# A change to a kernel

A Trainium2 kernel in raw Bass. Each change is traced through the code before it is run; then its result is given, and at the end why.

## The inputs

From the reference program:

~~~python
D_MODEL = 1024
BATCH = 1
SEQ = 512
DEPTH = 1
CHUNK = 64
MIX_WIDTH = D_MODEL
ATTN_WIDTH = MIX_WIDTH // 2
N_HEADS = 8
HEAD_DIM = ATTN_WIDTH // N_HEADS
POOL_WIDTH = MIX_WIDTH - ATTN_WIDTH
POOL_WINDOWS = (2, 4, 8, 16)
N_POOL_GROUPS = len(POOL_WINDOWS)
POOL_GROUP = POOL_WIDTH // N_POOL_GROUPS
IN_WIDTH = 3 * ATTN_WIDTH + N_HEADS + POOL_WIDTH
D_FF = -(-(8 * D_MODEL) // (3 * 256)) * 256
Q_BLOCK = 128
EPS = 1e-6
DEPTH_2 = 2
ROPE_THETA = 500000.0
NORM_EPS = 1e-6
N_MIXERS = 2
DA_HEADS = 8
DA_HEAD_DIM = D_MODEL // (2 * DA_HEADS)
DA_ROT = DA_HEAD_DIM // 4
MLA_HEADS = 16
MLA_Q_RANK = 384
MLA_KV_RANK = 256
MLA_NOPE = 64
MLA_ROPE = 32
MLA_V = 64
FFN_HIDDEN = 2816
CONV_WIDTH = 3
N_DA_LAYERS = (DEPTH_2 + N_MIXERS - 1) // N_MIXERS
N_MLA_LAYERS = DEPTH_2 // N_MIXERS
_drawn_inputs = setup_inputs
def setup_inputs(seed=0):
    out = dict(first_inputs(seed))
    for name, value in second_inputs(seed + 1).items():
        if name != "x":
            out[name + "_2"] = value
    return out
def setup_inputs(seed=0):
    import zlib
    import numpy as np
    out = dict(_drawn_inputs(seed))
    spreads = {}
    factors = {'attn_norm_g_2': 4.182,
     'ffn_norm_g_2': 6.633,
     'da_lam_q1_2': 8.0,
     'da_subln_g_2': 7.915,
     'mla_q_norm_g_2': 21.463,
     'mla_kv_norm_g_2': 23.728,
     'ffn_conv_b_2': 6.418,
     'final_norm_g_2': 32.286}
    for name, (base, spread) in spreads.items():
        noise = np.random.default_rng([zlib.crc32(name.encode()), seed]).standard_normal(out[name].shape)
        drawn = base * np.exp(spread * noise) if base else spread * noise
        out[name] = __import__('jax').numpy.asarray(drawn.astype(out[name].dtype))
    for name, factor in factors.items():
        out[name] = (out[name] * factor).astype(out[name].dtype)
    return out
~~~

## The kernel

This version passes the check below. Parts that the changes do not touch are left out, as marked.

~~~python
from contextlib import ExitStack
import concourse.bass as bass
from concourse import mybir
P = 128
S = 512
D = 1024
SLOT = 1024
FW = 528
EPS = 1e-6
PARTS = (range(0, 4), range(4, 8), range(8, 11))
BIG = float(2.0 ** 100)
F32 = mybir.dt.float32
# ... lines 13 to 16 left out
C_ID, C_MA, C_MC, C_IH, C_ONE = 0, 128, 256, 384, 576
# ... lines 18 to 27 left out
NT, NFS, NB, NRAW, NSP = 36, 9, 8, 2, 3
STN = 8
WAIT = "wait"
SIGNALS = {
    "load": {}, "tri_load": {}, "bf_load": {}, "lam_load": {}, "fin_load": {}, "out_store": {},
    "whi": {"act": 1}, "wlo": {"dve": 1}, "hi": {"act": 1}, "lo": {"dve": 1},
    "gemm_f": {"pe": 1}, "gemm_t": {"pe": 1}, "mix": {"pe": 1}, "add": {"dve": 1},
    "warm": {"pe": 1}, "x_turn": {"pe": 1}, "x_copy_a": {"act": 1}, "x_copy_v": {"dve": 1},
    "vec": {"pe": 1, "act": 1}, "cvec": {"pe": 1, "act": 1}, "consts": {"act": 1}, "blank": {"pool": 1},
# ... lines 37 to 43 stand in the diff
    "value_two": {"pe": 1}, "o_rest": {"dve": 1}, "o_both": {"dve": 1},
    "z_inverse": {"dve": 1}, "o_low": {"act": 1}, "o_sum": {"dve": 1}, "z_wide": {"pool": 1}, "spread": {"pe": 1},
    "o_sq": {"act": 1}, "o_copy": {"act": 1}, "o_scale": {"dve": 1},
    "gate_in": {"dve": 2}, "gate_exp": {"act": 2}, "gate_log": {"dve": 2}, "gate_zero": {"pool": 1}, "gate_sum": {"pe": 1},
    "gate_rows": {"dve": 2},
# ... lines 49 to 55 stand in the diff
class Step:
    def __init__(self, kind, fields):
        self.kind = kind
        for name, value in fields.items():
            object.__setattr__(self, name, value)
class Group:
    done = turned = two = False
    gated = True
    heads = 8
class Slot:
    def __init__(self, i):
        self.i, self.free, self.ready = i, [], []
class Ring:
    def __init__(self, n):
        self.fr = [Slot(i) for i in range(n)]
    def get(self):
        s = self.fr.pop(0)
        s.ready = []
        return s
    def put(self, s, *done):
        s.free = list(done)
        self.fr.append(s)
# ... lines 78 to 80 left out
    def wait_ge(self, sem, count):
        if self.past.get(id(sem), 0) < count:
            self.past[id(sem)] = count
            self.e.wait_ge(sem, count)
def counts(items):
    out = []
    for x in items:
        if isinstance(x, list):
            out += counts(x)
        elif x is not None:
            out.append(x)
    return out
LAG = {"pe": 100.0, "act": 40.0, "dve": 40.0, "pool": 120.0}
# ... lines 94 to 100 left out
def takes(kind, eng, f):
    def mm(n):
        return max(110.0, n / 2.26)
    def act(n, cols=0):
        return 170.0 + 93.0 * cols + 0.83 * n
    def dve(n):
        return 150.0 + 1.04 * n
# ... lines 108 to 113 stand in the diff
            return 3 * len(f["xs"]) * mm(f["width"])
        if kind == "mix":
            return 3 * mm(512)
# ... lines 117 to 129 left out
    if eng == "act":
        if kind in ("hi", "square"):
            return act(width_of(f["src"]), 0 if isinstance(f["scale"], float) else 1)
        if kind == "exp":
            return act(width_of(f["src"]), 1) + 290
        if kind == "tok_lat":
# ... lines 136 to 142 stand in the diff
        if kind == "lo":
            n = width_of(f["src"])
            return dve(n) if f["scale"] is None else 1.45 * dve(n) if f["from_x"] else 1.1 * dve(n)
# ... lines 146 to 150 left out
            return 190.0 + 220 + 240 + 1.0 * width_of(f["p1"])
        if kind == "wlo":
# ... lines 153 to 159 stand in the diff
def build(nc, a, out):
    with ExitStack() as ctx:
# ... lines 162 to 165 left out
        XT = sb("XT", [P, 8, S], F32)
        RAW = sb("RAW", [P, NRAW, SLOT], F32)
        WH = sb("WH", [P, NSP, SLOT], F32R)
        WL = sb("WL", [P, NSP, SLOT], F32R)
        R = sb("R", [P, NT, S], F32R)
        KT = sb("KT", [P, 16, S], F32R)
        PT = sb("PT", [P, 2, 20 * P], F32R)
        FS = sb("FS", [P, NFS, FW], F32)
        TOKS = [sb(f"TOK{n}", [P, 4, 676], F32) for n in range(2)]
        TOK = TOKS[0]
        RC = sb("RC", [P, 448], F32R)
        CN = sb("CN", [P, C_END], F32)
        VEC = sb("VEC", [P, V_END], F32)
        SM = sb("SM", [P, 672], F32)
        BK = [ctx.enter_context(nc.psum_tensor(f"bk{i}", [P, S], F32)) for i in range(NB)]
        on = {f"{kind}_{eng}": sem(f"{kind}_{eng}") for kind, engs in SIGNALS.items() for eng in engs}
# ... lines 182 to 186 left out
        s_kpe = sem("s_kpe")
        IDN, ONES = CN[:, C_ID:C_ID + P], CN[:, C_ONE:C_ONE + P]
        MASK_C, MASK_H, UPPER, LOWER = RC[:, 0:P], RC[:, P:2 * P], RC[:, 320:448], RC[:, 256:384]
# ... lines 190 to 192 left out
        def emit(kind, **fields):
            for eng, n in SIGNALS[kind].items():
                name = f"{kind}_{eng}"
                fields[eng + "0"] = made.get(name, 0)
                made[name] = fields[eng + "0"] + n
                newest[eng] = fields[eng] = (on[name], made[name])
            steps.append(Step(kind, fields))
            return steps[-1]
        strands, ready_at, free_at, tiled = [], {}, dict.fromkeys(LAG, 0.0), [False]
        def at_time(done):
            return ready_at.get((id(done[0]), done[1]), 0.0)
        def begins(eng, after):
            return max([free_at[eng]] + [at_time(d) + LAG[eng] for d in after])
        def emit(kind, **fields):
            t = None
            for eng, n in SIGNALS[kind].items():
                name = f"{kind}_{eng}"
                fields[eng + "0"] = made.get(name, 0)
                made[name] = fields[eng + "0"] + n
                newest[eng] = fields[eng] = (on[name], made[name])
                if n:
                    t = max(t or 0.0, begins(eng, fields.get("after", ())))
                    t += takes(kind, eng, fields)
                    if eng == "pe" and (kind == "pair") != tiled[0]:
                        t += 195.0
                        tiled[0] = kind == "pair"
                    ready_at[id(on[name]), made[name]] = t
                    free_at[eng] = t - HIDDEN[eng]
            st = Step(kind, fields)
            steps.append(st)
            return st
        def step(kind, **fields):
            return kind, fields
# ... lines 226 to 234 left out
        def spawn(gen, rank=1):
            serial[0] += 1
            strands.append(Strand(gen, (rank, serial[0])))
            return strands[-1]
# ... lines 239 to 271 left out
        def bank(use="one"):
            while not banks.fr or taken[use] >= cap[use]:
                yield None
            taken[use] += 1
            b = banks.get()
            b.use = use
            return b
        def put_bank(b, *done):
            taken[b.use] -= 1
            banks.put(b, *done)
# ... lines 282 to 291 left out
        def fill(pair, n=0):
# ... lines 293 to 310 left out
        def halves(dst_h, dst_l, src, after, scale=None, free=(), from_x=False):
            hi = yield step("hi", dst=dst_h, src=src, scale=1.0 if scale is None else scale, after=counts([*after, *free]))
            lo = yield step("lo", dst=dst_l, src=src, high=dst_h, scale=scale, from_x=from_x, after=[hi.act])
            return lo.dve
        def split_pair(pair, src, after, scale=None, rows=slice(0, P), from_x=False):
# ... lines 316 to 319 left out
        chunks = []
        def chunk(nk, width, *pieces):
            chunks.append((nk, width, pieces))
        def wap(w, r0, nk, c0, cw):
            return w[r0:r0 + nk * P, c0:c0 + cw].rearrange("(t p) c -> p t c", p=P)
# ... lines 325 to 327 left out
        m_in, uq, ukv, m_o = a["mla_w_in_2"][0], a["mla_w_uq_2"][0], a["mla_w_ukv_2"][0], a["mla_w_o_2"][0]
# ... lines 329 to 348 left out
        def plan_ffn(part, pieces, down, kept=False):
# ... lines 350 to 368 left out
        for part in range(len(PARTS)):
# ... lines 370 to 373 left out
        for g in (0, 1, 2):
            plan_rows(da_o, g * 256, 2)
# ... lines 376 to 389 stand in the diff
            plan_rows(m_o, g * 256, 2)
        plan_last_rows(m_o, 768)
        for part in range(len(PARTS)):
            plan_ffn(part, ((up2[1], 0), (up2[1], 2816)), dn2[1], part == len(PARTS) - 1)
        landed, lands, w_split, w_low, w_used = [], {}, {}, {}, {}
        kept = len(chunks) - 2 * len(PARTS[-1])
        def home(n):
            m, j = chunks[n][0] * chunks[n][1], n - kept
            if j < 0:
                return WH[:, n % NSP, 0:m], WL[:, n % NSP, 0:m]
# ... lines 400 to 405 stand in the diff
            landed.append(raw_cnt[n % NRAW])
        at, wires = [0], [0.0]
        def coming(n, t):
            nk, width, _ = chunks[n]
# ... lines 410 to 427 left out
        def weights():
            n = at[0]
            at[0] += 1
            while n not in w_low:
                yield None
            return n, chunks[n][0], w_low[n].dve
        def newest_use():
            return w_used[at[0] - 1]
        def gemm_f(X, nk_total, nm, evict, m0=0):
# ... lines 437 to 452 left out
        def gemm_t(X, nk_total, width, evict):
            bk, k = [None] * 4, 0
            while k < nk_total:
                n, nk, split = yield from weights()
                xs = [X[k + j] for j in range(nk)]
                while any(x.ready is None for x in xs):
                    yield None
                for t in range(4):
                    if bk[t] is None:
                        bk[t] = yield from bank("gemm")
                    st = yield step("gemm_t", n=n, t=t, bank=bk[t].i, o=0, width=width, xs=[(x.h.i, x.l.i) for x in xs], start=k == 0,
                                    stop=k + nk == nk_total, after=counts([split, *[x.ready for x in xs], *(bk[t].free if k == 0 else [])]))
                    if t == 3:
                        w_used[n] = st.pe
                    if k + nk == nk_total:
                        spawn(evict(t, bk[t], st.pe))
                k += nk
        def root(x, n, inv_d, after):
            v = small(n)
            st = yield step("root_in", x=x, v=v, inv_d=inv_d, after=counts(after))
            return (yield from root_of(v, n, st.dve))
# ... lines 474 to 606 left out
        kfree = [[] for _ in range(16)]
        kready = [None] * 16
# ... lines 609 to 615 left out
        ready_at[id(s_raw[0]), landed[0]], ready_at[id(s_raw[1]), landed[1]] = 5700.0, 6400.0
# ... lines 617 to 677 left out
        def turn_heads(tok, c0, width, n, after, ups, put):
            b = yield from bank()
            st = yield step("heads", bank=b.i, tok=tok, c0=c0 + n * width, width=width, after=counts([b.free, after]))
            ups.append(st.pe)
            done = yield from put(n, BK[b.i], st.pe)
            put_bank(b, *done)
        def q_tiles(rows, Q):
            def put(n, bank, done):
                lo = yield from split_pair(Q[n], bank[0:rows, :], [done], rows=slice(0, rows))
                return [lo]
            return put
        def k_pair(base):
            def put(n, bank, done):
                i = base + 4 * n
                lo = yield from halves(KT[:, i, :], KT[:, i + 1, :], bank[:, :], [done], None, [kfree[i + x] for x in range(4)])
# ... lines 693 to 707 stand in the diff
            heads = [(n, c) for n in range(len(pairs)) for c in ((0, 1) if gated else (0,))]
            order = [(n, spec) for n in range(len(pairs)) for spec in bundles]
# ... lines 710 to 984 left out
        def evict_v(G, t, src, done, r, view):
            while G.V[t // 2].h is None:
                yield None
            h, l = G.V[t // 2].h, G.V[t // 2].l
            if G.two:
                own = (h, l)[t % 2]
                sides = R[:, own.i, :].rearrange("p (h x c) -> p h x c", x=2, c=64)
                dh, dl, free = sides[:, :, 0, :], sides[:, :, 1, :], own.free
                src = src if view else src.rearrange("p (h c) -> p h c", c=64)
            else:
                o, free = (t % 2) * 256, h.free + l.free
# ... lines 996 to 1002 stand in the diff
            return lo
        def new_group(G, nq):
            G.kbase = 8 * (kset[0] % 2)
# ... lines 1006 to 1014 left out
        def qkv_group(G, g, N, kind, spent, prior=None, before=None):
# ... lines 1016 to 1062 left out
            def turn_k(n):
                while before and not before.valued:
                    yield None
                yield from turn_heads(g % 2, 256, P, n, G.cut, G.ups, k_pair(G.kbase))
                G.split += 1
                G.turned = G.split == 4
# ... lines 1069 to 1074 left out
            def ev_v(t, bk, done):
                while N.rooted is None:
                    yield None
                res = []
                if extra:
                    st = yield step("tok_f", dst=G.flog[:, t * 8:t * 8 + 8], src=BK[bk.i][:, 256:264], r=N.r[:, t:t + 1],
                                    after=counts([done, N.rooted]))
                    res.append(st.act)
                    G.tflog.append(st.act)
                lo = yield from evict_v(G, t, BK[bk.i][:, 0:256], done, N.r, False)
                put_bank(bk, lo, *res)
# ... lines 1086 to 1242 left out
        Gs = [Group() for _ in range(4)]
        for G in Gs:
# ... lines 1245 to 1252 left out
        def lam_sums():
# ... lines 1254 to 1260 left out
            st = yield step("lam", ls=ls, subg=subg, after=[st.act])
            for G in Gs:
# ... lines 1263 to 1269 stand in the diff
            G.two = True
        def ev_lat(NM, c0, width):
            def ev(t, bk, done):
                while NM.rooted is None or len(Gs[2].ups) < 4:
                    yield None
                st = yield step("tok_lat", t=t, c0=c0, width=width, bank=bk.i, r=NM.r[:, t:t + 1],
                                after=counts([done, Gs[2].ups, NM.rooted]))
                lat.toks.append(st.act)
# ... lines 1278 to 1294 stand in the diff
            free = counts([jk.free, lat.toks[n - 4:n]])
            for t in range(4):
                st = yield step("lat_sq", dst=FS[:, jk.i, 0:width], src=TOK[:, t, c0:c0 + width], z=ssq[:, o + t:o + t + 1],
                                after=free)
                free = [st.act]
            fsl.put(jk, st.act)
# ... lines 1301 to 1362 stand in the diff
                if g < 2:
                    st = yield step("mask_query", tok=tok, after=G.tq)
                    lat.masked[tok] = st.pool
# ... lines 1366 to 1369 left out
                t1, t2 = (FS[:, s.i, o:o + 256].rearrange("p (t h c) -> p t h c", t=4, c=16) for o in (0, 256))
                st = yield step("rope", v1=v[:, :, :, 64:80], v2=v[:, :, :, 80:96], cs=cs, sn=sn, t1=t1, t2=t2,
# ... lines 1372 to 1395 stand in the diff
            if g == 3:
                for pair in CX:
                    drop(pair, newest_use())
        fgg = small(8)
        def products():
# ... lines 1401 to 1431 left out
            for g in range(4):
                prior, before = (Gs[g - 1] if g else A1), (Gs[g - 2] if g > 1 else None)
# ... lines 1434 to 1446 left out
            NM = last.n
            cap["gemm"], cap["one"] = 5, 4
            for f in range(5):
# ... lines 1450 to 1457 stand in the diff
                yield from mla_group(Ms[g], g, Ms[g - 1] if g else None, Ms[g - 2] if g > 1 else None)
            for g in (1, 2):
                yield from till(Ms[g])
# ... lines 1461 to 1467 left out
        def way_out(O):
# ... lines 1469 to 1473 left out
            for ts, pieces in (((0, 1), whole), ((2,), whole), ((3,), parted)):
# ... lines 1475 to 1486 left out
                for j, piece in order:
                    if len(ws) == j:
                        ws.append((yield from weights()))
                    n, nk, split = ws[j]
                    xs = O[2 * (j // 2):2 * (j // 2) + 2]
                    while any(x.ready is None for x in xs):
                        yield None
                    for t in ts:
# ... lines 1495 to 1498 left out
                        w_used[n] = b.full = st.pe
                for t in ts:
# ... lines 1501 to 1507 stand in the diff
            b = yield from bank()
            st = yield step("out_turn", t=t, c=c, bank=b.i, after=counts([b.free, *x_done[4 * c:4 * c + 4]]))
# ... lines 1510 to 1512 left out
        def block_out(t, pieces, bs, xs, gb):
            z, v = small(len(pieces)), [small(1) for _ in pieces]
            for n, ((c, o, width), b) in enumerate(zip(pieces, bs)):
# ... lines 1516 to 1522 left out
                if n == 0:
                    part = yield step("root_in", x=z[:, 0:1], v=v[0], inv_d=1.0 / D, after=[sq.act])
                    gained = yield step("out_gain", dst=x.dst, g=FS[:, gb[0].i, 0:S], after=[sq.act, (s_fin, 32)])
                else:
                    part = yield step("out_in", v=v[n], z=z[:, n:n + 1], w=v[n - 1], after=[sq.act, part.dve])
            r, rooted = yield from root_of(v[-1], 1, part.dve)
# ... lines 1529 to 1600 left out
        def tensor_program(e):
            w = Engine(e)
            def three(dst, lh, ll, rh, rl, start, stop):
                e.matmul(dst, lh, rh, start=start, stop=False)
                e.matmul(dst, lh, rl, start=False, stop=False)
                return e.matmul(dst, ll, rh, start=False, stop=stop)
            def turn(dst, src, ident=IDN):
                return e.transpose(dst, src, ident)
            for st in steps:
# ... lines 1610 to 1612 left out
                if k == "gemm_f":
                    for done in st.after:
                        w.wait_ge(*done)
                    nk, width, _ = chunks[st.n]
                    m, top = st.m * P, len(st.xs) - 1
                    wh, wl = (x.rearrange("p (t c) -> p t c", c=width) for x in home(st.n))
                    for j, (xh, xl) in enumerate(st.xs):
                        mm = three(BK[st.bank][:, :], wh[:, j, m:m + P], wl[:, j, m:m + P], R[:, xh, :], R[:, xl, :],
                                   st.start and j == 0, st.stop and j == top)
                    mm.then_inc(on["gemm_f_pe"], 1)
                elif k == "gemm_t":
                    for done in st.after:
                        w.wait_ge(*done)
                    nk, width, _ = chunks[st.n]
                    t, top = slice(st.t * P, st.t * P + P), len(st.xs) - 1
                    wh, wl = (x.rearrange("p (t c) -> p t c", c=width) for x in home(st.n))
                    dst, cs = BK[st.bank][:, 0:st.width], slice(st.o, st.o + st.width)
                    for j, (xh, xl) in enumerate(st.xs):
                        e.matmul(dst, R[:, xh, t], wh[:, j, cs], start=st.start and j == 0, stop=False)
# ... lines 1632 to 1637 stand in the diff
                    wh, wl = (x[:, st.n % NSP, st.m * P:st.m * P + P] for x in (WH, WL))
                    three(BK[st.bank][:, :], wh, wl, R[:, st.x[0], :], R[:, st.x[1], :], True, True).then_inc(on["mix_pe"], 1)
                elif k == "warm":
                    for done in st.after:
                        w.wait_ge(*done)
                    e.matmul(BK[st.bank][:, :], R[:, st.i, 0:P], R[:, st.i, :], start=True, stop=True).then_inc(on["warm_pe"], 1)
                elif k == "x_turn":
                    for done in st.after:
                        w.wait_ge(*done)
                    for t in range(4):
                        mm = turn(BK[st.bank][:, t * P:t * P + P], st.src[t])
                    mm.then_inc(on["x_turn_pe"], 1)
# ... lines 1650 to 1653 left out
                elif k == "cvec":
# ... lines 1655 to 1657 left out
                    for n in range(4):
                        mm = turn(BK[st.bank][:, 88 * n:88 * n + 88], st.src[:, n * P:n * P + P], CN[0:88, C_ID:C_ID + 88])
# ... lines 1660 to 1735 left out
                elif k == "value_two":
                    for done in st.after:
                        w.wait_ge(*done)
                    for j, (v, o) in enumerate(st.vs):
                        g0, n = (5 * (3 - j) if st.odd else 6 * j + 1) * P, (4 - j) * P
                        e.matmul(BK[st.bank][:, j * P:S], R[:, v, o:o + P], PT[:, 0, g0:g0 + n], start=j == 0, stop=False)
                        mm = e.matmul(BK[st.bank][:, j * P:S], R[:, v, o:o + P], PT[:, 1, g0:g0 + n], start=False, stop=j == 3)
                    mm.then_inc(on["value_two_pe"], 1)
                elif k == "gate_sum":
# ... lines 1745 to 1747 left out
                    for n in range(4):
                        mm = e.matmul(BK[st.bank][:, n * P:S], st.lf[:, n * P:n * P + P], st.tri[:, 0:S - n * P],
                                      start=n == 0, stop=n == 3)
                    mm.then_inc(on["gate_sum_pe"], 1)
                elif k == "out_turn":
                    for done in st.after:
                        w.wait_ge(*done)
                    for f in range(4):
                        mm = turn(BK[st.bank][:, f * P:f * P + P], XT[:, 4 * st.c + f, st.t * P:st.t * P + P])
                    mm.then_inc(on["out_turn_pe"], 1)
        def vector_program(e):
# ... lines 1759 to 1761 left out
            for st in steps:
                k = st.kind
# ... lines 1764 to 1773 stand in the diff
                    high = st.high.bitcast(F32)
                    if st.scale is None:
                        e.tensor_tensor(st.dst, st.src, high, ALU.subtract).then_inc(on["lo_dve"], 1)
                    else:
                        times_add(st.dst, st.src, st.scale, high, ALU.mult, ALU.subtract).then_inc(on["lo_dve"], 1)
                elif k == "add":
                    for done in st.after:
                        w.wait_ge(*done)
                    e.tensor_tensor(XT[:, st.m, :], BK[st.bank][:, :], XT[:, st.m, :], ALU.add).then_inc(on["add_dve"], 1)
# ... lines 1783 to 1909 left out
                elif k == "settle":
                    for done in st.after:
                        w.wait_ge(*done)
                    times_add(XT[:, st.f, :], XT[:, st.f, :], col(V_FG + st.f), st.bc, ALU.mult, ALU.mult).then_inc(on["settle_dve"], 1)
# ... lines 1914 to 1920 left out
                elif k == "lam":
                    for done in st.after:
                        w.wait_ge(*done)
                    e.tensor_tensor(st.ls[:, 2:3], st.ls[:, 1:2], st.ls[:, 0:1], ALU.subtract).then_inc(on["lam_dve"], 1)
                    w.wait_ge(on["lam_dve"], st.dve0 + 1)
# ... lines 1926 to 1935 stand in the diff
                    e.tensor_scalar(st.dst, st.src, float(96 ** -0.5), None, ALU.mult).then_inc(on["q_root_dve"], 1)
                    w.wait_ge(*st.dve)
                elif k == "out_in":
                    for done in st.after:
                        w.wait_ge(*done)
                    times_add(st.v, st.z, 1.0 / D, st.w, ALU.mult, ALU.add).then_inc(on["out_in_dve"], 1)
                elif k == "out_gain":
                    for done in st.after:
                        w.wait_ge(*done)
                    e.tensor_tensor(st.dst, st.dst, st.g, ALU.mult).then_inc(on["out_gain_dve"], 1)
                elif k == "out_add":
                    for done in st.after:
                        w.wait_ge(*done)
                    e.tensor_tensor(st.dst, st.src, st.dst, ALU.add).then_inc(on["out_add_dve"], 1)
                elif k == "out_scale":
                    for done in st.after:
                        w.wait_ge(*done)
                    times_add(st.dst, st.dst, st.r, st.g, ALU.mult, ALU.mult).then_inc(on["out_scale_dve"], 1)
        def scalar_program(e):
# ... lines 1955 to 1961 left out
            for at_step, st in enumerate(steps):
                k = st.kind
                if k == "whi":
                    nk, width, _ = chunks[st.n]
                    r, m = st.n % NRAW, nk * width
# ... lines 1967 to 1973 stand in the diff
                    e.activation(st.dst, st.src, ACT.Copy, scale=st.scale).then_inc(on["hi_act"], 1)
                elif k == "x_copy_a":
                    for done in st.after:
                        w.wait_ge(*done)
                    e.activation(XT[:, st.f, :], BK[st.bank][:, :], ACT.Copy).then_inc(on["x_copy_a_act"], 1)
                elif k == "vec":
                    w.wait_ge(*st.pe)
                    e.activation(VEC[:, st.lo:st.hi], BK[st.bank][:, st.lo:st.hi], ACT.Copy).then_inc(on["vec_act"], 1)
                    w.wait_ge(*st.act)
                elif k == "cvec":
                    w.wait_ge(*st.pe)
                    e.activation(VEC[:, V_CV:V_END], BK[st.bank][:, 0:352], ACT.Copy).then_inc(on["cvec_act"], 1)
# ... lines 1986 to 2008 left out
                elif k == "out_root":
                    for done in st.after:
                        w.wait_ge(*done)
                    e.activation(st.dst, st.dst, ACT.Copy, scale=st.r).then_inc(on["out_root_act"], 1)
                elif k == "over_copy":
                    for done in st.after:
                        w.wait_ge(*done)
                    e.activation(st.dst, BK[st.bank][:, :], ACT.Copy).then_inc(on["over_copy_act"], 1)
                elif k == "tok_qk":
# ... lines 2018 to 2020 left out
                    e.activation(TOKS[st.tok][:, st.t, 256:512], BK[st.bank][:, 256:512], ACT.Copy, scale=st.rk).then_inc(on["tok_qk_act"], 1)
                elif k == "tok_q":
                    for done in st.after:
                        w.wait_ge(*done)
# ... lines 2025 to 2035 stand in the diff
                    dst = TOK[:, st.t, st.c0:st.c0 + st.width]
                    e.activation(dst, BK[st.bank][:, 0:st.width], ACT.Copy, scale=st.r).then_inc(on["tok_lat_act"], 1)
                elif k == "tok_f":
                    for done in st.after:
                        w.wait_ge(*done)
                    e.activation(st.dst, st.src, ACT.Copy, scale=st.r).then_inc(on["tok_f_act"], 1)
                elif k == "key_row":
# ... lines 2043 to 2045 left out
                    e.activation(st.dst, st.src, ACT.Copy, scale=sel).then_inc(on["key_row_act"], 1)
                elif k == "exp":
                    for done in st.after:
                        w.wait_ge(*done)
                    e.activation(st.dst, st.src, ACT.Exp, scale=1.0, bias=st.bias, accum_out=st.z).then_inc(on["exp_act"], 1)
# ... lines 2051 to 2203 left out
~~~

## The check

Each version is built for the chip and then run in the instruction-level simulator with its race detector on. The run must end, and the outputs must be finite and agree with the reference within bounds. A version can fail by a data race, a semaphore race, a deadlock, NaN or inf, wrong values, a read of memory that it has not written, or a refusal by the build. The simulator fills memory that was never written with NaN and refuses most reads of bytes that still belong to an earlier tile.

## Change 1, to the kernel above

~~~diff
--- before.py
+++ after.py
@@ -37,7 +37,7 @@
     "square": {"act": 1}, "acc": {"pool": 1}, "sums": {"pe": 1}, "root_in": {"dve": 1}, "root_ez": {"dve": 1}, "root_exp": {"act": 2}, "root_out": {"dve": 3},
     "eighth": {"dve": 1}, "both_in": {"dve": 2}, "both_out": {"dve": 2},
     "over": {"pe": 1}, "over_copy": {"act": 1},
-    "tok_qk": {"act": 1}, "tok_q": {"act": 1}, "tok_k": {"act": 1}, "tok_lat": {"act": 1}, "tok_f": {"act": 1},
+    "tok_qk": {"act": 1}, "tok_q": {"act": 1}, "kv_scale": {"dve": 1}, "kv_f": {"pe": 1}, "kv_t": {"pe": 1}, "tok_lat": {"act": 1}, "tok_f": {"act": 1},
     "rope": {"pool": 3}, "heads": {"pe": 1},
     "key_row": {"act": 1}, "score": {"pe": 1}, "pair": {"pe": 1}, "max": {"dve": 1}, "exp": {"act": 1},
     "p_one": {"dve": 2}, "p_two": {"dve": 3}, "z_sq": {"dve": 1}, "turn": {"pe": 1}, "value": {"pe": 1},
@@ -49,7 +49,7 @@
     "scaled": {"dve": 1}, "silu": {"act": 1}, "tap2": {"act": 1}, "tap1": {"dve": 1}, "tap0": {"dve": 1},
     "prod": {"dve": 1}, "u_zero": {"pool": 1}, "window": {"pool": 1}, "ramp": {"pool": 1}, "less": {"dve": 1},
     "fg_cols": {"dve": 1}, "settle": {"dve": 1}, "lam_in": {"dve": 1}, "lam_exp": {"act": 1}, "lam": {"dve": 3},
-    "lat_sq": {"act": 1}, "kv_mean": {"dve": 1}, "q_root": {"dve": 1}, "kpe_copy": {}, "mask_key": {"pool": 1}, "mask_query": {"pool": 1},
+    "lat_sq": {"act": 1}, "q_root": {"dve": 1}, "kpe_copy": {}, "mask_key": {"pool": 1}, "mask_query": {"pool": 1},
     "out_turn": {"pe": 1}, "out_copy": {"act": 1}, "out_add": {"dve": 1}, "out_sq": {"act": 1}, "out_in": {"dve": 1},
     "out_gain": {"dve": 1}, "out_root": {"act": 1}, "out_scale": {"dve": 1},
 }
@@ -108,6 +108,10 @@
     if eng == "pe":
         if kind == "gemm_f":
             return 3 * len(f["xs"]) * mm(512)
+        if kind == "kv_f":
+            return 6 * mm(512)
+        if kind == "kv_t":
+            return 12 * mm(256)
         if kind == "warm":
             return 430.0
         if kind == "gemm_t":
@@ -136,7 +140,7 @@
             return act(f["width"], 1)
         if kind == "whi":
             return 210.0 + 0.83 * f["m"]
-        return {"tap2": 805.0, "silu": 625.0, "tok_qk": 890.0, "tok_q": 584.0, "tok_k": 482.0, "o_copy": 683.0,
+        return {"tap2": 805.0, "silu": 625.0, "tok_qk": 890.0, "tok_q": 584.0, "o_copy": 683.0,
                 "key_row": 710.0, "root_exp": 450.0, "lat_sq": 660.0, "consts": 510.0, "vec": 220.0, "cvec": 470.0, "tok_f": 270.0,
                 "gate_exp": 500.0, "lam_exp": 210.0}.get(kind, 600.0)
     if eng == "dve":
@@ -153,7 +157,7 @@
             return 175.0 + 1.07 * f["m"]
         return {"add": 682.0, "tap1": 743.0, "tap0": 743.0, "settle": 745.0, "root_in": 165.0, "root_ez": 165.0,
                 "root_out": 570.0, "both_in": 370.0, "both_out": 370.0, "eighth": 170.0, "lam_in": 500.0, "lam": 500.0,
-                "gate_in": 400.0, "gate_log": 560.0, "gate_rows": 1450.0, "out_in": 160.0, "z_sq": 160.0, "kv_mean": 170.0, "z_inverse": 160.0, "q_root": 170.0, "fg_cols": 160.0}.get(kind, 690.0)
+                "gate_in": 400.0, "gate_log": 560.0, "gate_rows": 1450.0, "out_in": 160.0, "z_sq": 160.0, "kv_scale": 1230.0, "z_inverse": 160.0, "q_root": 170.0, "fg_cols": 160.0}.get(kind, 690.0)
     if kind == "rope":
         return 5000.0 if width_of(f["v1"]) == 256 else 2100.0
     return {"acc": 1675.0, "window": 1250.0, "ramp": 220.0, "z_wide": 1300.0}.get(kind, 120.0)
@@ -376,14 +380,21 @@
         plan_last_rows(da_o, 768)
         for part in range(len(PARTS)):
             plan_ffn(part, ((up2[0], 0), (up2[0], 2816)), dn2[0])
+        for k, n in ((0, 3), (3, 3), (6, 2)):
+            chunk(n, 288, (0, wap(m_in, k * P, n, 384, 288)))
         for k in range(0, 8, 2):
             chunk(2, 384, (0, wap(m_in, k * P, 2, 0, 384)))
-        for k, n in ((0, 3), (3, 3), (6, 2)):
-            chunk(n, 288, (0, wap(m_in, k * P, n, 384, 288)))
+        keyed = set()
+        def plan_kv(g):
+            keyed.add(len(chunks))
+            chunk(2, 512, (0, wap(ukv, 0, 2, g * 512, 512)))
         for g in range(4):
+            if g == 0:
+                plan_kv(g)
             chunk(2, 384, (0, wap(uq, 0, 2, g * 384, 384)))
             chunk(1, 384, (0, wap(uq, 256, 1, g * 384, 384)))
-            chunk(2, 512, (0, wap(ukv, 0, 2, g * 512, 512)))
+            if g:
+                plan_kv(g)
             if g == 2:
                 plan_rows(m_o, 0, 2)
         for g in (1, 2):
@@ -400,6 +411,16 @@
             pairs = [KT[:, 2 * q:2 * q + 2, :].rearrange("p a c -> p (a c)") for q in range(8)]
             pairs += [PT[:, x, y * SLOT:y * SLOT + SLOT] for x in (0, 1) for y in (0, 1)]
             return pairs[j], pairs[len(PARTS[-1]) * 2 + j]
+        def sides(n, view):
+            if n in keyed:
+                return view.rearrange("p (u x c) -> p x u c", x=2, c=64)
+            return view
+        def split_sides(n, view):
+            if n in keyed:
+                return view.rearrange("p (x u c) -> p x u c", x=2, c=64)
+            return view
+        def keys_or_values(n, x):
+            return (w[:, x * 512:x * 512 + 512].rearrange("p (t c) -> p t c", c=256) for w in home(n))
         raw_cnt = [0] * NRAW
         for n, (nk, width, pieces) in enumerate(chunks):
             raw_cnt[n % NRAW] += 16 * len(pieces)
@@ -693,15 +714,6 @@
                 kready[i] = [lo]
                 return [lo]
             return put
-        def k_tiles64(base):
-            def put(n, bank, done):
-                i = base + 2 * n
-                while i not in lat.k:
-                    yield None
-                lo = yield from halves(KT[0:64, i, :], KT[0:64, i + 1, :], bank[0:64, :], [done], None, kfree[i] + kfree[i + 1])
-                kready[i] = [lo, lat.k[i]]
-                return [lo]
-            return put
         def paired(groups, kind, lag, bundles):
             gated = kind == "fg"
             pairs = [(G, h) for G in groups for h in (0, 1)]
@@ -996,7 +1008,7 @@
                 dh, dl = R[:, h.i, o:o + 256], R[:, l.i, o:o + 256]
                 if view:
                     dh, dl = (d.rearrange("p (h c) -> p h c", c=64) for d in (dh, dl))
-            lo = yield from halves(dh, dl, src, [done], r[:, t:t + 1], free)
+            lo = yield from halves(dh, dl, src, [done], None if r is None else r[:, t:t + 1], free)
             G.vr.append(lo)
             if len(G.vr) == 4:
                 G.vready = G.vr
@@ -1263,7 +1275,7 @@
                 G.nlam, G.subg = ls[:, 3:4], subg
         lat = Group()
         lat.k, lat.ups, lat.toks, lat.masked = {}, [], [], {}
-        lat.rooted = None
+        lat.rooted = lat.scaled = None
         CX = [Pair() for _ in range(5)]
         Ms = [Group() for _ in range(4)]
         for G in Ms:
@@ -1278,17 +1290,18 @@
                 put_bank(bk, st.act)
             return ev
         def turn_lat(f):
-            n = 4 if f < 3 else 8
-            while len(lat.toks) < n:
+            n = 8 if f < 3 else 4
+            while len(lat.toks) < n or n == 4 and lat.scaled is None:
                 yield None
             yield from fill(CX[f])
             b = yield from bank()
-            st = yield step("heads", bank=b.i, tok=0, c0=f * P, width=P, after=counts([b.free, lat.toks[n - 4:n]]))
+            st = yield step("heads", bank=b.i, tok=0, c0=f * P, width=P,
+                            after=counts([b.free, lat.toks[n - 4:n] if f < 3 else lat.scaled]))
             lat.ups.append(st.pe)
             lo = yield from split_pair(CX[f], BK[b.i][:, :], [st.pe], col(V_QN + f))
             put_bank(b, lo)
         def sq_lat(ssq, c0, width, o):
-            n = 4 if c0 == 0 else 8
+            n = 8 if c0 == 0 else 4
             while len(lat.toks) < n:
                 yield None
             jk = yield from fslot()
@@ -1301,62 +1314,89 @@
             return st.act
         def latents():
             ssq, rqs = small(8), small(4)
-            yield from sq_lat(ssq, 0, 384, 0)
-            lat.squared = yield from sq_lat(ssq, 384, 256, 4)
-            st = yield step("kv_mean", x=ssq[:, 4:8], after=[lat.squared])
-            r, rooted = yield from root(ssq[:, 0:8], 8, 1.0 / 384, [st.dve])
-            lat.rkv, lat.rqs = r[:, 4:8], rqs
-            st = yield step("q_root", dst=rqs, src=r[:, 0:4], after=[rooted])
-            lat.rooted = st.dve
+            squared = yield from sq_lat(ssq, 384, 256, 4)
+            r, rooted = yield from root(ssq[:, 4:8], 4, 1.0 / 256, [squared])
+            st = yield step("kv_scale", dst=TOK[:, :, 384:640], r=r, after=[rooted])
+            lat.scaled = st.dve
+            lat.squared = yield from sq_lat(ssq, 0, 384, 0)
+            r, rooted = yield from root(ssq[:, 0:4], 4, 1.0 / 384, [lat.squared])
+            st = yield step("q_root", dst=rqs, src=r, after=[rooted])
+            lat.rqs, lat.rooted = rqs, st.dve
         def kpe():
-            while len(lat.toks) < 8:
+            while len(lat.toks) < 4:
                 yield None
+            toks = lat.toks[0:4]
             masked = yield step("mask_key", after=[])
             cs, sn = (CN[:, o:o + 64].rearrange("p (t c) -> p t c", c=16) for o in (C_CML, C_SML))
             s = yield from fslot()
             t1, t2 = (FS[:, s.i, o:o + 64].rearrange("p (t c) -> p t c", c=16) for o in (0, 64))
             st = yield step("rope", v1=TOK[:, :, 640:656], v2=TOK[:, :, 656:672], cs=cs, sn=sn, t1=t1, t2=t2,
-                            after=counts([s.free, lat.toks]))
+                            after=counts([s.free, toks]))
             fsl.put(s, st.pool)
+            while lat.scaled is None:
+                yield None
             b = yield from bank()
-            st = yield step("heads", bank=b.i, tok=0, c0=576, width=100, after=counts([b.free, masked.pool, st.pool, lat.toks]))
+            st = yield step("heads", bank=b.i, tok=0, c0=576, width=100, after=counts([b.free, masked.pool, st.pool, lat.scaled]))
             lat.ups.append(st.pe)
             four = BK[b.i][64:100, :].unsqueeze(1).to_broadcast([36, 4, S])
             lo = yield from halves(KT[64:100, 0:8:2, :], KT[64:100, 1:8:2, :], four, [st.pe], None, counts(kfree[0:8]))
             for i in range(0, 8, 2):
                 lat.k[i] = lo
             put_bank(b, lo)
-            while len(Ms[0].kups) < 4:
+            while len(Ms[0].kin) < 4:
                 yield None
-            emit("kpe_copy", i0=8, i1=16, after=counts([lo, Ms[0].kups[3], kfree[8:16]]))
-            ready_at[id(s_kpe), 16] = at_time(Ms[0].kups[3]) + 8500.0
+            emit("kpe_copy", i0=8, i1=16, after=counts([lo, Ms[0].kin[3], kfree[8:16]]))
+            ready_at[id(s_kpe), 16] = at_time(Ms[0].kin[3]) + 8500.0
             for i in range(8, 16, 2):
                 lat.k[i] = (s_kpe, 16)
         for G in Ms:
-            G.kups = []
+            G.kin = []
         def mla_group(G, g, prior, before):
             new_group(G, 4)
             G.heads, G.turned = 0, True
-            G.tq, G.tk, G.qups, G.rope = [], [], [], None
+            G.tq, G.qups, G.rope = [], [], None
             tok = 1 - g % 2
             in_line(G.V, G.O, *[[q] for q in G.Q])
-            def free(part):
-                used = Gs[3].ups if g == 0 else lat.ups if g == 1 else before.qups if part == "q" else before.kups
+            def ev_q(t, bk, done):
+                used = Gs[3].ups if g == 0 else lat.ups if g == 1 else before.qups
                 while lat.rooted is None or len(used) < (6 if g == 1 else 4):
                     yield None
-                return [used, lat.squared] if g == 1 else used
-            def ev_q(t, bk, done):
-                after = yield from free("q")
-                st = yield step("tok_q", tok=tok, t=t, bank=bk.i, r=lat.rqs[:, t:t + 1], after=counts([done, after, lat.rooted]))
+                st = yield step("tok_q", tok=tok, t=t, bank=bk.i, r=lat.rqs[:, t:t + 1],
+                                after=counts([done, used, lat.squared, lat.rooted]))
                 G.tq.append(st.act)
                 put_bank(bk, st.act)
-            def ev_kv(t, bk, done):
-                bv = BK[bk.i][:, :].rearrange("p (h c) -> p h c", c=128)
-                after = yield from free("k")
-                st = yield step("tok_k", tok=tok, t=t, src=bv[:, :, 0:64], r=lat.rkv[:, t:t + 1], after=counts([done, after, lat.rooted]))
-                G.tk.append(st.act)
-                lo = yield from evict_v(G, t, bv[:, :, 64:128], done, lat.rkv, True)
-                put_bank(bk, st.act, lo)
+            def ev_k(m, bk, done):
+                while before and not before.valued:
+                    yield None
+                for n in (2 * m, 2 * m + 1):
+                    i, rows = G.kbase + 2 * n, slice(64 * (n % 2), 64 * (n % 2) + 64)
+                    while i not in lat.k or len(G.kin) < n:
+                        yield None
+                    lo = yield from halves(KT[0:64, i, :], KT[0:64, i + 1, :], BK[bk.i][rows, :], [done], None, kfree[i] + kfree[i + 1])
+                    kready[i] = [lo, lat.k[i]]
+                    G.kin.append(lo)
+                put_bank(bk, *G.kin[2 * m:2 * m + 2])
+            def ev_v(ts, bk, done):
+                for t in ts:
+                    src = BK[bk.i][:, 256 * (t % 2):256 * (t % 2) + 256].rearrange("p (h c) -> p h c", c=64)
+                    lo = yield from evict_v(G, t, src, done, None, True)
+                put_bank(bk, lo)
+            def keys_values():
+                n, _, split = yield from weights()
+                xs = CX[3:5]
+                while any(x.ready is None for x in xs):
+                    yield None
+                after = [split, *[x.ready for x in xs]]
+                for m in (0, 1):
+                    b = yield from bank("gemm")
+                    st = yield step("kv_f", n=n, m=m, bank=b.i, xs=[(x.h.i, x.l.i) for x in xs], after=counts([after, b.free]))
+                    spawn(ev_k(m, b, st.pe))
+                for ts in ((0, 1), (2, 3)):
+                    b = yield from bank("gemm")
+                    st = yield step("kv_t", n=n, ts=ts, bank=b.i, xs=[(x.h.i, x.l.i) for x in xs], after=counts([after, b.free]))
+                    if ts[0]:
+                        w_used[n] = st.pe
+                    spawn(ev_v(ts, b, st.pe))
             def turn_in():
                 while len(G.tq) < 4:
                     yield None
@@ -1372,24 +1412,21 @@
                                 after=counts([s.free, G.tq]))
                 fsl.put(s, st.pool)
                 G.rope = [st.pool, lat.masked[tok]]
-            def turn_k(n):
-                while len(G.tk) < 4 or before and not before.valued or len(G.kups) < n:
-                    yield None
-                kready[G.kbase + 2 * n] = None
-                yield from turn_heads(tok, 400, 64, n, G.tk, G.kups, k_tiles64(G.kbase))
             def turn_q(n):
-                while G.rope is None or G.Q[n].h is None or len(G.qups) < n or len(G.kups) < n + 1:
+                while G.rope is None or G.Q[n].h is None or len(G.qups) < n:
                     yield None
                 yield from turn_heads(tok, 0, 100, n, G.rope, G.qups, q_tiles(100, G.Q))
-                while kready[G.kbase + 2 * n] is None or G.heads < n:
+                while len(G.kin) <= n or G.heads < n:
                     yield None
                 G.heads += 1
             spawn(turn_in())
             for n in range(4):
-                spawn(turn_k(n))
                 spawn(turn_q(n))
+            if g == 0:
+                yield from keys_values()
             yield from gemm_t(CX[0:3], 3, 384, ev_q)
-            yield from gemm_t(CX[3:5], 2, 512, ev_kv)
+            if g:
+                yield from keys_values()
             if g == 2:
                 yield from till(before)
                 yield from residual(before.O, 2)
@@ -1450,8 +1487,8 @@
                 spawn(turn_lat(f), 0)
             spawn(latents(), 0)
             spawn(kpe(), 0)
+            yield from gemm_t(NM.X, 8, 288, ev_lat(NM, 384, 288))
             yield from gemm_t(NM.X, 8, 384, ev_lat(NM, 0, 384))
-            yield from gemm_t(NM.X, 8, 288, ev_lat(NM, 384, 288))
             NM.free_x(newest_use())
             attention(Ms, 4)
             for g in range(4):
@@ -1501,7 +1538,7 @@
                     spawn(block_out(t, pieces, [bk[t, piece] for piece in pieces], [xt[t, 0], xt[t, 1]], gb), 0)
         def x_back(t, c, x):
             x.slot = x.ready = None
-            x.free, x.dst = counts([Ms[3].qups, Ms[3].kups]), TOK[:, t, 0:S]
+            x.free, x.dst = counts([Ms[3].qups]), TOK[:, t, 0:S]
             if c:
                 x.slot = yield from fslot()
                 x.free, x.dst = x.slot.free, FS[:, x.slot.i, 0:S]
@@ -1632,6 +1669,27 @@
                         e.matmul(dst, R[:, xl, t], wh[:, j, cs], start=False, stop=False)
                         mm = e.matmul(dst, R[:, xh, t], wl[:, j, cs], start=False, stop=st.stop and j == top)
                     mm.then_inc(on["gemm_t_pe"], 1)
+                elif k == "kv_f":
+                    for done in st.after:
+                        w.wait_ge(*done)
+                    m, top = st.m * P, len(st.xs) - 1
+                    wh, wl = keys_or_values(st.n, 0)
+                    for j, (xh, xl) in enumerate(st.xs):
+                        mm = three(BK[st.bank][:, :], wh[:, j, m:m + P], wl[:, j, m:m + P], R[:, xh, :], R[:, xl, :],
+                                   j == 0, j == top)
+                    mm.then_inc(on["kv_f_pe"], 1)
+                elif k == "kv_t":
+                    for done in st.after:
+                        w.wait_ge(*done)
+                    top = len(st.xs) - 1
+                    wh, wl = keys_or_values(st.n, 1)
+                    for o, at_t in zip((0, 256), st.ts):
+                        t, dst = slice(at_t * P, at_t * P + P), BK[st.bank][:, o:o + 256]
+                        for j, (xh, xl) in enumerate(st.xs):
+                            e.matmul(dst, R[:, xh, t], wh[:, j, :], start=j == 0, stop=False)
+                            e.matmul(dst, R[:, xl, t], wh[:, j, :], start=False, stop=False)
+                            mm = e.matmul(dst, R[:, xh, t], wl[:, j, :], start=False, stop=j == top)
+                    mm.then_inc(on["kv_t_pe"], 1)
                 elif k == "mix":
                     for done in st.after:
                         w.wait_ge(*done)
@@ -1764,10 +1822,10 @@
                 if k == "wlo":
                     nk, width, _ = chunks[st.n]
                     r, m = st.n % NRAW, nk * width
-                    high, low = home(st.n)
-                    for done in st.after:
-                        w.wait_ge(*done)
-                    e.tensor_tensor(low, RAW[:, r, 0:m], high.bitcast(F32), ALU.subtract).then_inc(on["wlo_dve"], 1)
+                    high, low = (split_sides(st.n, x) for x in home(st.n))
+                    for done in st.after:
+                        w.wait_ge(*done)
+                    e.tensor_tensor(low, sides(st.n, RAW[:, r, 0:m]), high.bitcast(F32), ALU.subtract).then_inc(on["wlo_dve"], 1)
                 elif k == "lo":
                     for done in st.after:
                         w.wait_ge(*done)
@@ -1926,10 +1984,11 @@
                     e.tensor_scalar(st.ls[:, 3:4], st.ls[:, 2:3], -0.2, None, ALU.add).then_inc(on["lam_dve"], 1)
                     e.tensor_scalar(st.subg, col(V_SL), 0.8, None, ALU.mult).then_inc(on["lam_dve"], 1)
                     w.wait_ge(*st.dve)
-                elif k == "kv_mean":
-                    for done in st.after:
-                        w.wait_ge(*done)
-                    e.tensor_scalar(st.x, st.x, 384.0 / 256.0, None, ALU.mult).then_inc(on["kv_mean_dve"], 1)
+                elif k == "kv_scale":
+                    for done in st.after:
+                        w.wait_ge(*done)
+                    r = st.r.unsqueeze(2).to_broadcast([P, 4, 256])
+                    e.tensor_tensor(st.dst, st.dst, r, ALU.mult).then_inc(on["kv_scale_dve"], 1)
                 elif k == "q_root":
                     for done in st.after:
                         w.wait_ge(*done)
@@ -1967,7 +2026,7 @@
                     w.wait_ge(s_raw[r], landed[st.n])
                     for done in st.after:
                         w.wait_ge(*done)
-                    e.activation(home(st.n)[0], RAW[:, r, 0:m], ACT.Copy).then_inc(on["whi_act"], 1)
+                    e.activation(split_sides(st.n, home(st.n)[0]), sides(st.n, RAW[:, r, 0:m]), ACT.Copy).then_inc(on["whi_act"], 1)
                 elif k == "hi":
                     for done in st.after:
                         w.wait_ge(*done)
@@ -2025,11 +2084,6 @@
                     dst = TOKS[st.tok][:, st.t, 0:400].rearrange("p (h c) -> p h c", c=100)[:, :, 0:96]
                     src = BK[st.bank][:, 0:384].rearrange("p (h c) -> p h c", c=96)
                     e.activation(dst, src, ACT.Copy, scale=st.r).then_inc(on["tok_q_act"], 1)
-                elif k == "tok_k":
-                    for done in st.after:
-                        w.wait_ge(*done)
-                    dst = TOKS[st.tok][:, st.t, 400:656].rearrange("p (h c) -> p h c", c=64)
-                    e.activation(dst, st.src, ACT.Copy, scale=st.r).then_inc(on["tok_k_act"], 1)
                 elif k == "tok_lat":
                     for done in st.after:
                         w.wait_ge(*done)
~~~

### Trace

1. The hunks, in order.
- `SIGNALS`: `tok_k` and `kv_mean` go; `kv_scale` (dve), `kv_f` and `kv_t` (pe) come, each counting 1. `takes` gets matching times.
- Chunk plan: the 288-wide latent chunks move before the 384-wide; for g=0 the 512-wide `ukv` chunk moves before `uq`; `keyed` records the four `ukv` indices.
- `sides`, `split_sides`, `keys_or_values`: a new layout of those chunks in WH/WL. `k_tiles64` goes; `evict_v` accepts `r` None.
- `turn_lat`, `sq_lat`, `latents`, `kpe`: key/value columns 384:640 of TOK come first and are scaled in place.
- `mla_group`: keys go straight from PSUM to KT through `ev_k`; values leave two token tiles per bank through `ev_v`; `kups` becomes `kin`; `turn_k` goes.
- The latent gemms swap; `x_back` drops `kups`; the tensor, vector and scalar programs follow.

2. Do chunks meet their consumers in order? Latents: 288 chunks (3,3,2), then four 384 chunks; the calls are `gemm_t(NM.X, 8, 288, ...)` then `384`. Group 0: plan kv, uq 2, uq 1; calls `keys_values()`, then `gemm_t(CX[0:3], 3, 384, ev_q)`. Groups 1 to 3: uq first, kv after, and for g=2 `plan_rows(m_o, 0, 2)` follows. All orders match.

3. Is the weight layout right? A kv chunk is 2·512 = 1024 columns, equal to SLOT. Raw column = t·512 + h·128 + x·64 + c, so u = 4t+h (8 values). The destination puts x=0 in 0:512 at t·256 + h·64 + c, and `keys_or_values(n, 0)` reads `(t c)` with c=256. For m=1, columns 128:256 are heads 2 and 3; `ev_k` takes rows 0:64 for n=2 and 64:128 for n=3. `whi` and `wlo` permute both sides alike. The raw view has three free dimensions (64×2, 128×8, 1×64), as many as the existing rope operand `v[:, :, :, 64:80]` has.

4. Weight reuse: `w_used[n]` is set only for `ts[0]` = 2, the last of four steps reading the slot. The Trainium skill's TensorE page says matmuls complete in program order, so that one count covers both `kv_f` and both `kv_t`. It also covers `drop(pair, newest_use())` at g=3. `NM.free_x(newest_use())` still follows both latent gemms.

5. Latent scaling. `lat_sq` on 384:640 waits for `lat.toks[0:4]`; `root` waits for it; `kv_scale` waits for `rooted`, so the in-place write follows the squares and the copies. Inverse width 1/256 on `ssq[:, 4:8]` replaces the 384/256 trick. `turn_lat` for f=3,4 (columns 384, 512) and the `kpe` transpose at 576:676 both wait for `lat.scaled`. Rope touches 640:672 only, outside the scaling. Keys and values then need no `r`, which fits `None`. The broadcast operand is [P,4,256] with step 0 innermost, as a read; it agrees in shape with the destination.

6. Could `lat.toks[0:4]` hold a 384-wide copy? The 288-wide evict strands are spawned first and meet the same condition; the picker is left out. The old order rested on the same counts, so nothing printed shows an inversion.

7. TOK overwrite in group 1: `tok_q` writes columns up to 396 of TOKS[0]. Its readers include five latent transposes and one kpe transpose (`len(used) < 6`), plus `lat.squared`; `kv_scale`, which reads and writes 384:640, comes before the transposes that wait for `lat.scaled`; the first squares ran earlier on the same in-order ACT queue and fed the root chain. Group 0 waits for `Gs[3].ups`; groups 2 and 3 for `before.qups`. `x_back` waits for `Ms[3].qups`: the same `heads_pe` semaphore at a later count, so it also covers the latent reads of 400:512.

8. Keys, first trips: g=0 waits for `lat.k[0]`, set by kpe; kpe needs `lat.scaled` and one bank, not Ms[0]. kpe then waits for `len(Ms[0].kin)` = 4 and copies to KT 8:16, which releases g=1. No cycle. For g=2, `before.valued` precedes reading `kfree[i]`, so overwrites of KT 0:8 follow the old readers. `kready[i]` is assigned before `G.kin.append(lo)`, and `turn_q` raises `heads` only when `len(G.kin) > n`.

9. Banks: `keys_values` can hold four gemm banks while g=2 waits for Ms[0]. Caps are 5 and 4 over 8 banks; with four held, four remain for attention. The removed evict also could hold four while waiting for V. The residual comes after `till(before)`, when key banks can drain. The slot order inside `fill` is left out; no printed line closes a wait loop.

10. Is the row shift legal? `ev_k` reads PSUM rows 64:128 and writes KT[0:64]. On DVE the inputs are one PSUM operand and one SBUF operand; the skill's VectorE page has the back end compare start partitions of SBUF inputs only, and allows just one tensor from PSUM. Both hold.

11. Accumulation in `kv_t`: columns 0:256 finish all six matmuls before the second token tile starts at 256:512 with `start`. The skill's PSUM page says a first matmul clears bits, not data, across the bank; the finished group is unharmed. Bank return carries the last `lo`, whose count includes the earlier one on `lo_dve`.

12. Bank sharing in `ev_v`: ACT runs `hi` for t=0, DVE then `lo` for t=0, while ACT's `hi` for t=1 waits only for `done` and `own.free`. So ACT reads columns 256:512 while DVE reads 0:256 of the same bank and quadrants. That page counts read against read as a collision on the chip. Both are reads, though, so no byte is written concurrently; whether the check's detector flags reads is not shown. In `ev_k` the overlapping reads use rows 0:64 and 64:128, different quadrants.

13. Weighing: layout, order, scaling and reuse all close by printed lines. The riskiest new access is the unordered pair of reads in step 12; as memory traffic it has no writer, since the PE rewrite waits for `put_bank(bk, lo)`. The forecast is a pass, with a bank conflict the main alternative.

Verdict before the run: it passes the check (chance of passing: 66 in 100).

### Result

The version failed with a data race.

~~~text
PsumBankConflict: PSUM bank conflict (core 0): DVE READ(bk6) and the earlier Activation READ(bk6) both use PSUM bank 6, partitions 0-31, and nothing orders them: the earlier instruction is Activation instruction #789 and engine DVE is only synchronized with Activation instructions through #787.
Prior Instruction I-16424 : ACT Activation wait:S[q_root_dve]>=1 out=[dt.float32r@R_set+13824:[[18432, 128], [128, 4], [1, 64]]] in=[dt.float32@bk6_set+256:[[512, 128], [1, 256]], 0, 1, 0] func=ActivationFunctionType.Copy  update:S[hi_act]++1
Current Instruction I-13318 : DVE TensorTensor wait:S[hi_act]>=232 out=[dt.float32r@R_set+13376:[[18432, 128], [128, 4], [1, 64]]] in=[dt.float32@bk6_set:[[512, 128], [1, 256]], dt.float32@R_set+13312:[[18432, 128], [128, 4], [1, 64]]] op=AluOpType.subtract  update:S[lo_dve]++1
~~~

## Trying a fix

Step 12 found it: Activation #789 is the second tile's `hi`, DVE is synchronized only through #787, the first's `hi`, and both read bk6, partitions 0-31. A repair must hold `hi` behind the previous `lo`; `ev_v` alone does this. `ev_k` uses disjoint quadrants.

~~~diff
--- before.py
+++ after.py
@@ -1380,5 +1380,5 @@
                 for t in ts:
                     src = BK[bk.i][:, 256 * (t % 2):256 * (t % 2) + 256].rearrange("p (h c) -> p h c", c=64)
-                    lo = yield from evict_v(G, t, src, done, None, True)
+                    done = lo = yield from evict_v(G, t, src, done, None, True)
                 put_bank(bk, lo)
             def keys_values():
~~~

The second `hi` now waits for the first `lo`, which waited for the first `hi` and so for the matmuls; the second `lo` already waits for its own `hi`. All four reads of a bank become one chain, with no wait cycle, since the first `lo` depends on nothing of the second tile. The last `lo` still frees the bank. A later fault hidden by this one, such as wrong values or another conflict in left-out lines, is the remaining risk. Chance of passing: 82 in 100.

The patched version passed the check.

The pass confirms that one order between the two tiles' reads closes the conflict. The patched version cures the fault: `done` is now the first `lo`, whose wait for the first `hi` also carries the wait for the matmuls. The try's "must" is too strong: the first `lo` could instead wait for the second `hi`. It was not run on a chip. The patch gives up ACT's freedom to run the second `hi` before DVE's first `lo`. The printed code shows no second place to mend.

## Why change 1 failed

PSUM is guarded by bank and quadrant, whichever columns are touched. The Trainium skill's PSUM page measured ScalarE-read with VectorE-read there raising `PSUM_COLLISION`, mostly with wrong data, so on a chip the values could come out wrong where the reads overlap in time.

In the passing kernel a value bank held one token tile. ACT ran `tok_k` and then `hi`, and the DVE `lo` waited for that `hi`, which covered both ACT reads.

The trace in hindsight. Step 12 found the exact pair: "ACT reads columns 256:512 while DVE reads 0:256 of the same bank and quadrants". It also stated that the chip counts read against read as a collision. It then dismissed the pair because "no byte is written concurrently", the rule for ordinary memory, and because the detector's treatment of reads "is not shown". The run shows that the check's detector applies the bank rule to two reads.

The printed wait `after=[hi.act]` in `halves`, against `for t in ts:`, settled that nothing orders the first `lo` against the second `hi`, which waits only for `done` and the free counts of its own tile. Step 13 repeated the error with "has no writer" and ranked the conflict below a pass. Step 12's contrast with `ev_k` is sound: rows 0:64 and 64:128 are different quadrants. Step 10 credits the limit of one PSUM tensor input to the VectorE page; the PSUM page states it, and the rule itself holds.

To carry over. When a change packs two evictions into one PSUM bank, check that any two accesses to one bank and quadrant by different engines among TensorE, ACT and DVE are ordered, disjoint columns and read against read included. A wait on the same half's `hi` does not order the other half's if that one comes later on ACT.
